# A change to a kernel

A Trainium2 kernel in raw Bass. Each change is traced through the code before it is run; then its result is given, and at the end why.

## The inputs

From the reference program:

~~~python
D_MODEL = 1024
BATCH = 1
SEQ = 1024
DEPTH = 2
GRID_W = 64
CTX_LEN = 256
N_MOD = 6
EPS = 1e-6
ROPE_BASE = 10000.0
QBLK = 128
NEG_INF = -1e30
A_HEADS = 12
A_NOPE = 64
A_ROPE = 32
A_QK = A_NOPE + A_ROPE
A_V = 64
A_Q_LORA = 256
A_KV_LORA = 128
A_IN = A_Q_LORA + A_KV_LORA + A_ROPE
B_GROUPS = 4
B_GDIM = 64
B_WIDTH = B_GROUPS * B_GDIM
EVEN_IN = A_IN + B_WIDTH
EVEN_MIX = A_HEADS * A_V + B_WIDTH
C_HEADS = 12
C_KV_HEADS = 4
C_GROUP = C_HEADS // C_KV_HEADS
C_HDIM = 64
C_WINDOW = 128
C_QW = C_HEADS * C_HDIM
C_KW = C_KV_HEADS * C_HDIM
D_GROUPS = 4
D_GDIM = 64
D_WIDTH = D_GROUPS * D_GDIM
D_WINDOWS = (2, 4, 8, 16)
ODD_IN = C_QW + 2 * C_KW + D_WIDTH
ODD_MIX = C_QW + D_WIDTH
D_FF = 2816
CONV_W = 3
N_EVEN = (DEPTH + 1) // 2
N_ODD = DEPTH // 2
kernel_name = 'hybrid_mla_fnet_swa_pool_dit'
_drawn_inputs = setup_inputs
def setup_inputs(seed: int = 0) -> dict:
    key = jax.random.key(seed)
    ks = iter(jax.random.split(key, 32))
    D = D_MODEL
    def nrm(shape, scale):
        return jax.random.normal(next(ks), shape, jnp.float32) * scale
    def gain(shape):
        return 1.0 + nrm(shape, 0.02)
    return {
        'x': nrm((BATCH, SEQ, D), 1.0),
        'c': nrm((BATCH, D), 1.0),
        'ctx': nrm((BATCH, CTX_LEN, D), 1.0),
        'c_ctx': nrm((D,), 1.0),
        'mod_w': nrm((DEPTH, D, N_MOD * D), 0.5 * D ** -0.5),
        'mod_b': nrm((DEPTH, N_MOD * D), 0.01),
        'norm1_g': gain((DEPTH, D)),
        'norm2_g': gain((DEPTH, D)),
        'mla_w_in': nrm((N_EVEN, D, EVEN_IN), D ** -0.5),
        'mla_cq_g': gain((N_EVEN, A_Q_LORA)),
        'mla_ckv_g': gain((N_EVEN, A_KV_LORA)),
        'mla_w_uq': nrm((N_EVEN, A_Q_LORA, A_HEADS * A_QK), A_Q_LORA ** -0.5),
        'mla_w_ukv': nrm((N_EVEN, A_KV_LORA, A_HEADS * (A_NOPE + A_V)), A_KV_LORA ** -0.5),
        'mla_q_g': gain((N_EVEN, A_QK)),
        'mla_k_g': gain((N_EVEN, A_QK)),
        'fnet_w': nrm((N_EVEN, B_GROUPS, B_GDIM, B_GDIM), B_GDIM ** -0.5),
        'even_w_out': nrm((N_EVEN, EVEN_MIX, D), EVEN_MIX ** -0.5),
        'win_w_in': nrm((N_ODD, D, ODD_IN), D ** -0.5),
        'win_q_g': gain((N_ODD, C_HDIM)),
        'win_k_g': gain((N_ODD, C_HDIM)),
        'win_sink': nrm((N_ODD, C_KV_HEADS, C_GROUP), 0.5),
        'pool_w': nrm((N_ODD, D_GROUPS, D_GDIM, D_GDIM), D_GDIM ** -0.5),
        'pool_scale': 0.5 + nrm((N_ODD, D_WIDTH), 0.1),
        'odd_w_out': nrm((N_ODD, ODD_MIX, D), ODD_MIX ** -0.5),
        'ffn_up': nrm((DEPTH, D, 2 * D_FF), D ** -0.5),
        'ffn_conv_w': nrm((DEPTH, CONV_W, 2 * D_FF), CONV_W ** -0.5),
        'ffn_conv_b': nrm((DEPTH, 2 * D_FF), 0.01),
        'ffn_down': nrm((DEPTH, D_FF, D), D_FF ** -0.5),
    }
def setup_inputs(seed=0):
    import zlib
    import numpy as np
    out = dict(_drawn_inputs(seed))
    spreads = {}
    factors = {'ctx': 3.727,
     'mod_b': 4.363,
     'norm1_g': 8.0,
     'norm2_g': 6.51,
     'mla_cq_g': 8.0,
     'mla_ckv_g': 8.0,
     'mla_q_g': 8.0,
     'mla_k_g': 8.0,
     'win_q_g': 8.0,
     'win_k_g': 8.0,
     'win_sink': 8.0,
     'pool_scale': 4.642,
     'ffn_conv_b': 8.0}
    for name, (base, spread) in spreads.items():
        noise = np.random.default_rng([zlib.crc32(name.encode()), seed]).standard_normal(out[name].shape)
        drawn = base * np.exp(spread * noise) if base else spread * noise
        out[name] = __import__('jax').numpy.asarray(drawn.astype(out[name].dtype))
    for name, factor in factors.items():
        out[name] = (out[name] * factor).astype(out[name].dtype)
    return out
~~~

## The kernel

This version passes the check below. Parts that the changes do not touch are left out, as marked.

~~~python
from contextlib import ExitStack, contextmanager
from itertools import count
import numpy as np
import concourse.bass as bass
from concourse import mybir
F32 = mybir.dt.float32
BF16 = mybir.dt.bfloat16
F32R = mybir.dt.float32r
ALU = mybir.AluOpType
ACT = mybir.ActivationFunctionType
AX_X = mybir.AxisListType.X
ds = bass.ds
# ... lines 13 to 21 left out
BANK = 512
# ... lines 23 to 93 left out
def program(nc, a, out):
    ctx = ExitStack()
    with ctx:
# ... lines 97 to 122 left out
        def big(off, *shape):
            assert off + int(np.prod(shape)) <= ARENA, (off, shape, ARENA)
            t = nc.alloc_sbuf_tensor_at(f"part{next(parts)}", [P, *shape], F32, offset=BASE + 4 * off, align_bytes=4)
            return t[(slice(None),) * (1 + len(shape))]
# ... lines 127 to 129 left out
        def ps(bank, n, rows=slice(0, P)):
            return PS[rows, bank * BANK:bank * BANK + n]
        ident = cst[:, C_IDENT:C_IDENT + P]
        ones = cst[:, C_ONES:C_ONES + P]
# ... lines 134 to 136 left out
        def input_and_mods(norm, rhs, take):
# ... lines 138 to 164 left out
            with ExitStack() as c2:
# ... lines 166 to 233 left out
                def _(pe):
                    def part(g, k, w):
                        for j in range(4):
                            mm = pe.matmul(ps(MB[g], BANK, slice(32 * j, 32 * j + 32)), sil[:, k, :],
# ... lines 238 to 328 left out
        def split_norm(tag, layer, which, n, uh, ul, lnb, tt1, end=ARENA):
            chunks = [c for c in CH if c[0] < n]
            streams = [x for x in STREAMS if x[0] < n]
            s = {n_: nc.alloc_semaphore(tag + n_) for n_ in ("sq", "sum", "acc", "ln", "rinv", "t", "uh", "ul")}
            acc = big(end - T, T)
            sq = [big(end - (4 - b) * T, T) for b in range(2)]
            tt = [acc, tt1]
            class parts:
                sems = s
                halves = uh, ul
                def square(act, k):
# ... lines 340 to 343 left out
                    act.activation((acc if k == 0 else sq[k % 2])[:, :n], X[:, k, 0:n], ACT.Square)\
                        .then_inc(s["sq"], 1)
                def act_inverse(act):
                    act.wait_ge(s["acc"], 1)
# ... lines 348 to 358 left out
                def pe(pe):
                    pe.wait_ge(s["sum"], KT - 1)
                    for c0, c1 in chunks:
                        mm = pe.matmul(PS[:, c0:c1], ones, acc[:, c0:c1], start=True, stop=True)
                    mm.then_inc(s["acc"], 1)
                def add(dve, k):
# ... lines 365 to 367 left out
                    dve.tensor_tensor(acc[:, :n], acc[:, :n], sq[k % 2][:, :n], ALU.add).then_inc(s["sum"], 1)
# ... lines 369 to 389 left out
        class Chunked:
            def __init__(self, tag, layer, which, n, seq, u, sq, acc, tt, banks):
                self.s = {n_: nc.alloc_semaphore(tag + n_) for n_ in ("sq", "sum", "acc", "ln", "rinv", "t", "uh", "ul")}
# ... lines 393 to 398 left out
                self.acc = big(acc, T)
# ... lines 400 to 404 left out
            def square(self, act, i):
# ... lines 406 to 410 left out
                act.activation(self.sq[i % 2][:, :hi - lo] if m else self.acc[:, lo:hi], X[:, m, lo:hi], ACT.Square)\
                    .then_inc(self.s["sq"], 1)
            def add(self, dve, i):
# ... lines 414 to 419 left out
                dve.tensor_tensor(self.acc[:, lo:hi], self.acc[:, lo:hi], self.sq[i % 2][:, :hi - lo], ALU.add)\
                    .then_inc(self.s["sum"], 1)
            def total(self, pe, c):
                lo, hi = self.chunks[c]
                pe.wait_ge(self.s["sum"], self.adds(self.pieces(c)[-1]))
                pe.matmul(ps(self.banks[c], hi - lo), ones, self.acc[:, lo:hi], start=True, stop=True)\
                    .then_inc(self.s["acc"], 1)
            def inverse(self, act, c):
                lo, hi = self.chunks[c]
                act.wait_ge(self.s["acc"], c + 1)
                act.activation(self.acc[:, lo:hi], ps(self.banks[c], hi - lo), ACT.Ln, bias=eps[:, 0:1], scale=1.0 / D)\
                    .then_inc(self.s["ln"], 1)
                act.wait_ge(self.s["ln"], c + 1)
                act.activation(self.acc[:, lo:hi], self.acc[:, lo:hi], ACT.Exp, scale=-0.5).then_inc(self.s["rinv"], 1)
# ... lines 434 to 440 left out
            def apply(self, dve, c, hook=None, start=0, end=KT):
# ... lines 442 to 451 left out
                for k in range(start, end):
# ... lines 453 to 455 left out
                    dve.scalar_tensor_tensor(out=self.tt[j % 2][:, :hi - lo], in0=X[:, k, lo:hi],
                                             scalar=gsc[:, (2 * self.layer + self.which) * KT + k, v:v + 1],
                                             in1=self.acc[:, lo:hi], op0=ALU.mult, op1=ALU.mult).then_inc(self.s["t"], 1)
# ... lines 459 to 641 left out
                s = {f"{n_}{b}": sem(f"{tag}{n_}{b}") for n_ in ("mm", "taken") for b in range(2)}
# ... lines 643 to 764 left out
        def ffn_seven(layer, norm, ahead, after=None, nxt=None, stored=None):
# ... lines 766 to 772 left out
            with ExitStack() as c2:
# ... lines 774 to 824 left out
                if CONTEXT:
                    QK = [(0, 4), (4, 8), (8, 12), (12, 16), (16, 19), (19, 22)]
                    down_at = [(x, x + BANK) for x in (38464, 40512, 18432, 19456, 36416)]
                else:
                    QK = [(0, 6), (6, 12), (12, 17), (17, 22)]
                    down_at = [(11264, 15360), (T_AT, T_AT + 6 * P), (30720, 30720 + 6 * P), (32768, 32768 + 6 * P)]
                NQ, NB, QW = len(QK), len(down_at), (QK[0][1] - QK[0][0]) * P
# ... lines 832 to 864 left out
                s = {n_: sem(tag + n_) for n_ in
                     ("cw", "wa0", "wa1", "wb0", "wb1", "T", "hi", "lo", "first", "plain", "phi", "plo", "mm", "p1", "m", "u3",
                      "c22", "c21", "c12", "cen", "left", "conv", "silu", "mul", "st", "ur", "rec", "S", "shi", "slo",
                      "wdh", "wdl", "wq", "acc", "gh", "gl")
                     + tuple(f"wd{j}" for j in range(NB)) + tuple(f"g{k}" for k in range(FT))}
# ... lines 870 to 903 left out
                def _(sp):
# ... lines 905 to 916 left out
                    def down(e):
                        if e >= NB:
                            sp.wait_ge(s["wq"], e - NB + 1)
# ... lines 920 to 928 left out
                        sp.dma_start(wd[e % NB][:, :(k1 - k0) * P], a["w_down"][layer][m][:, k0 * P:k1 * P])\
                            .then_inc(s[f"wd{e % NB}"], 16)
# ... lines 931 to 934 left out
                    def result(c, m):
                        sp.wait_ge(s["acc"], KT * c + m + 1)
# ... lines 937 to 950 left out
                    def with_context():
# ... lines 952 to 962 left out
                        for e in range(NQ * KT * NCH):
# ... lines 964 to 972 left out
                            q = e - (NQ * (2 * KT - 1) + NB)
# ... lines 974 to 1055 left out
                def _(pe):
# ... lines 1057 to 1088 left out
                    def plain(p):
                        at_least(pe, "conv", 2 * (p - 1))
                        for i, (_, at_) in enumerate(EVEN):
                            pe.wait_ge(s["plo"], quarter(p, i))
                            for j in range(HALF):
                                cols = slice(j * P, (j + 1) * P)
# ... lines 1095 to 1099 left out
                    def pair(p):
                        b = p % 2
                        at_least(pe, "conv", 2 * (p - 1))
                        for i, (x, b_) in enumerate(PRODUCTS):
# ... lines 1104 to 1106 left out
                            for j in range(HALF):
                                if p == F and i in (1, 2, 3, 6):
                                    pe.wait_ge(s["slo"], HALF * (i - 1 if i < 4 else 3) + j + 1)
                                cols = slice(j * P, (j + 1) * P)
# ... lines 1111 to 1127 left out
                    def down(e):
                        c, m, (k0, k1) = piece(e)
                        if k0 == 0:
                            if c:
                                pe.wait_ge(s["acc"], KT * (c - 1) + m + 1)
# ... lines 1133 to 1137 left out
                        for k in range(k0, k1):
# ... lines 1139 to 1146 left out
                            cols = slice((k - k0) * P, (k - k0 + 1) * P)
                            mm = three(down_bank(c, m), wdh[e % NB][:, cols], wdl[e % NB][:, cols], *x, k == 0, k == FT - 1)
# ... lines 1149 to 1157 left out
                    for e in range(NQ * KT * NCH):
                        down(e)
                        if after and e == NQ * (2 * KT + 2) + 2:
                            pe.wait_ge(s["acc"], 2 * KT + 2)
                            after.total(pe, 0)
                @block.scalar
                def _(act):
# ... lines 1165 to 1223 left out
                    def down_high(e):
                        j = e % NB
                        act.wait_ge(s[f"wd{j}"], 16 * (e // NB + 1))
# ... lines 1227 to 1291 left out
                    def slot(e):
# ... lines 1293 to 1301 left out
                        if 2 * one + 4 <= e < 2 * one + 4 + KT:
                            m = e - 2 * one - 4
                            act.wait_ge(s["acc"], KT + m + 1)
# ... lines 1305 to 1310 left out
                        for m in range(KT - 1):
                            if e == 2 * one + max(14 + 2 * m, 8 + NQ * m):
                                act.wait_ge(s["acc"], 2 * KT + m + 1)
# ... lines 1314 to 1421 left out
                def _(dve):
# ... lines 1423 to 1442 left out
                        dve.tensor_tensor(R1l[j], raw_u(1, 2 * j), raw_u(1, 2 * j + 1), ALU.add).then_inc(s["S"], 1)
                        dve.wait_ge(s["S"], 3 * j + 1)
                        dve.tensor_tensor(R2l[j], R1l[j], raw_u(0, 2 * j), ALU.subtract).then_inc(s["S"], 1)
                        dve.wait_ge(s["S"], 3 * j + 2)
                        dve.tensor_tensor(XC[j], XC[j], wide(R2l[j]), ALU.subtract).then_inc(s["S"], 1)
                    def difference(j):
                        dve.tensor_tensor(R3l[j], raw_u(0, 2 * j), raw_u(1, 2 * j), ALU.subtract).then_inc(s["S"], 1)
# ... lines 1450 to 1498 left out
                    def apply(c, start):
# ... lines 1500 to 1507 left out
                        for k in range(start, KT):
# ... lines 1509 to 1512 left out
                            dve.scalar_tensor_tensor(out=norm.tt[i % 2][:, :BANK], in0=X[:, k, lo:hi],
                                                     scalar=gsc[:, (2 * layer + 1) * KT + k, 0:1],
                                                     in1=norm.acc[:, lo:hi], op0=ALU.mult, op1=ALU.mult)\
# ... lines 1516 to 1519 left out
                    def down_low(e):
                        j = e % NB
# ... lines 1522 to 1529 left out
                    def added(q):
# ... lines 1531 to 1534 left out
                        dve.scalar_tensor_tensor(out=xs, in0=down_bank(c, m), scalar=moda(layer, 5, m, v), in1=xs,
                                                 op0=ALU.mult, op1=ALU.add).then_inc(s["acc"], 1)
                    def context_t(k):
                        if k >= 2:
                            dve.wait_ge(s["xul"], k - 1)
                        dve.scalar_tensor_tensor(out=xt[k % 2], in0=X[:, k, SEQ:T],
                                                 scalar=gsc[:, (2 * layer + 1) * KT + k, 1:2],
                                                 in1=norm.acc[:, SEQ:T], op0=ALU.mult, op1=ALU.mult).then_inc(s["xt"], 1)
# ... lines 1543 to 1633 left out
                    def next_t(k):
# ... lines 1635 to 1639 left out
                        dve.scalar_tensor_tensor(out=after.tt[k % 2][:, :hi - lo], in0=X[:, k, lo:hi],
                                                 scalar=gsc[:, (2 * after.layer + after.which) * KT + k, 0:1],
                                                 in1=after.acc[:, lo:hi], op0=ALU.mult, op1=ALU.mult).then_inc(after.s["t"], 1)
# ... lines 1643 to 1793 left out
        def latents_and_fourier(loaded):
# ... lines 1795 to 1814 left out
            COS, SIN, NYQ = slice(0, HALF), slice(HALF, 2 * HALF), slice(2 * HALF, 2 * HALF + 1)
            parts = [((0, 1), 256, W_CQG), ((2,), 128, W_CKVG)]
            with ExitStack() as c2:
                s = {n: sem("lf_" + n) for n in
                     ("w", "df", "dc", "sq", "acc", "ln", "rinv", "u", "v", "vc", "zero", "eo", "fw", "fwc",
# ... lines 1820 to 1838 left out
                def _(act):
# ... lines 1840 to 1844 left out
                    for i, (tiles, width, _) in enumerate(parts):
                        act.wait_ge(s["acc"], tiles[-1] + 1)
# ... lines 1847 to 1865 left out
                def _(pe):
# ... lines 1867 to 1872 left out
                    for i, (tiles, _, _) in enumerate(parts):
                        for t_ in tiles:
                            pe.wait_ge(s["sq"], n + 1)
                            for c, (lo, hi) in enumerate(CH):
                                mm = pe.matmul(ps(3 * i + c, hi - lo), ones, sq[:, n, lo:hi],
                                               start=(t_ == tiles[0]), stop=(t_ == tiles[-1]))
                            mm.then_inc(s["acc"], 1)
# ... lines 1880 to 1900 left out
                    for p in range(2):
                        mm = pe.matmul(ps(6, 2 * P, slice(0, 1))[:, p * P:(p + 1) * P], H[:, 4 + p, HALF:HALF + 1],
# ... lines 1903 to 1917 left out
                    for lo, hi in CH:
                        bank = 6 + lo // BANK if lo < SEQ else 5
                        mm = pe.matmul(ps(bank, hi - lo, slice(0, A_QK)), rot0[:, 1, :], SK[0:A_QK, lo:hi],
# ... lines 1921 to 1930 left out
                    for p in range(2):
# ... lines 1932 to 1934 left out
                        mm = pe.matmul(ps(5, 2)[:, p:p + 1], AMID[0:1, p * P:(p + 1) * P], ones[0:1, 0:1],
# ... lines 1936 to 1946 left out
                def _(dve):
# ... lines 1948 to 1964 left out
                    dve.tensor_copy(AMID[0:1, :], ps(6, 2 * P, slice(0, 1))).then_inc(s["abc"], 1)
# ... lines 1966 to 1997 left out
        def heads0(src, loaded):
# ... lines 1999 to 2008 left out
            qh, ql, kh, kl = [halves(kind) for kind in ("qh", "ql", "kh", "kl")]
# ... lines 2010 to 2013 left out
            acc = [Xf[:, n * T:(n + 1) * T] for n in range(2)]
# ... lines 2015 to 2029 left out
            NU = 11
            NA = NU - 1
# ... lines 2032 to 2034 left out
            OB, RB, TB = 3, 4, 6
            MB = [RB, TB, RB + 1]
            NB = [5, 7]
# ... lines 2038 to 2041 left out
            with ExitStack() as c2:
                s = {n: sem("h0_" + n) for n in
                     ("one", "one1", "pad", "pad1", "S", "P", "PV", "raw", "rawc",
                      "sq", "nt", "ln", "rinv", "t1", "ts", "ta", "out", "hi", "lo", "cast", "vs", "mx", "mc", "mn", "mrow",
                      "mr", "o", "bc", "lnr", "rs", "fin", "ad")}
# ... lines 2047 to 2058 left out
                def finish(dve, h, tile, half):
                    dve.wait_ge(s["rs"], h + 1)
                    for n, (lo, w) in enumerate(((0, BANK), (BANK, BANK), (SEQ, P), (SEQ + P, P))):
                        rows_, at = slice(64 * (n % 2), 64 * (n % 2) + 64), BANK * (n // 2)
# ... lines 2063 to 2095 left out
                def _(pool):
                    for n, x in enumerate((kh[0], kl[0], qh[0], ql[0])):
# ... lines 2098 to 2101 left out
                    def values(p):
                        at_least(pool, "PV", NU * (p - 1))
# ... lines 2104 to 2111 left out
                    def add(h, u):
                        ac, p = acc[h % 2], pr[u % 3]
                        pool.wait_ge(s["P"], NS * h + min(2 * u + 2, NS))
                        if u == 1:
                            at_least(pool, "bc", h - 1)
                            op = pool.tensor_tensor(ac[:, 0:SEQ], pr[0][:, :], p[:, :], ALU.add)
                        elif u < 10:
                            pool.wait_ge(s["ad"], NA * h + u - 1)
                            op = pool.tensor_tensor(ac[:, 0:SEQ], ac[:, 0:SEQ], p[:, :], ALU.add)
                        else:
                            op = pool.tensor_tensor(ac[:, SEQ:T], p[:, 0:CTX], p[:, CTX:2 * CTX], ALU.add)
                        op.then_inc(s["ad"], 1)
# ... lines 2124 to 2126 left out
                    for h in range(A_HEADS):
                        for u in range(1, NU):
# ... lines 2129 to 2135 left out
                def _(pe):
                    def three(out, b, keys, lo, hi):
                        pe.matmul(out, kh[b][:, keys], qh[b][:, lo:hi], start=True, stop=False)
                        pe.matmul(out, kh[b][:, keys], ql[b][:, lo:hi], start=False, stop=False)
                        return pe.matmul(out, kl[b][:, keys], qh[b][:, lo:hi], start=False, stop=True)
                    def qk(h, b, u):
                        for n in range(2):
                            i = 2 * u + n
                            if u < 10:
# ... lines 2145 to 2151 left out
                                three(ps(i % 3, BANK), b, slice(u * P, (u + 1) * P), n * BANK, (n + 1) * BANK)\
                                    .then_inc(s["S"], 1)
                            else:
                                if n == 0:
                                    at_least(pe, "P", NS * h + i - 2)
                                mm = three(ps(2, BANK)[:, n * CTX:(n + 1) * CTX], b, slice((8 + n) * P, (9 + n) * P), SEQ, T)
                                if n == 1:
                                    mm.then_inc(s["S"], 1)
                    def pv(h, b, u):
# ... lines 2161 to 2165 left out
                        if u < 10:
                            for c in range(2):
                                mm = pe.matmul(ps(OB, BANK, slice(64 * c, 64 * c + 64)), vs[b][:, u, :],
# ... lines 2169 to 2177 left out
                    def spread(h, b):
                        pe.wait_ge(s["ad"], NA * h + NA)
                        ac = acc[b]
                        for c in range(2):
                            pe.matmul(ps(TB + 1, BANK, slice(64 * c, 64 * c + 64)), ones[:, 0:64],
                                      ac[:, c * BANK:(c + 1) * BANK], start=True, stop=True)
                        pe.wait_ge(s["o"], 2 * h + 2)
                        for c in range(2):
                            mm = pe.matmul(PS[64 * c:64 * c + 64, CS:CS + P], ones[:, 0:64],
                                           ac[:, SEQ + c * P:SEQ + (c + 1) * P], start=True, stop=True)
                        mm.then_inc(s["bc"], 1)
                    def project(p, b, use, w):
# ... lines 2190 to 2200 left out
                        if w < 3:
                            mm = pe.matmul(ps(PB[w], hi - lo, slice(0, 64)), wq[b][:, 2 * P:W_QK], H[:, 2, lo:hi],
# ... lines 2203 to 2208 left out
                    def squares(p, w):
# ... lines 2210 to 2213 left out
                        pe.matmul(ps(NB[w % 2], hi - lo, slice(0, A_QK)), ones[0:A_QK, 0:A_QK], src,
                                  start=True, stop=True).then_inc(s["nt"], 1)
                    def step(kind, n, p, b, use):
# ... lines 2217 to 2242 left out
                        if kind == "row":
                            pe.wait_ge(s["mn"], p + 1)
                            for n in range(10):
                                mm = pe.matmul(ps(RB + n // 4, BANK, slice(96, 97))[:, (n % 4) * P:(n % 4 + 1) * P],
                                               mcb[:, n:n + 1], identb[:, :], start=True, stop=True)
                            mm.then_inc(s["mrow"], 1)
                    def head(h, b, use, prep, before):
                        for u in range(NU):
                            if u + 1 < NU:
# ... lines 2252 to 2261 left out
                    for u in range(NU):
# ... lines 2263 to 2273 left out
                def _(act):
                    def project(p, w):
# ... lines 2276 to 2278 left out
                        if w < 3:
                            at_least(act, "out", 6 * p)
                            act.activation(kx[0:64, lo:hi], ps(PB[w], n, slice(0, 64)), ACT.Copy,
                                           scale=sml[0:64, W_G0 + 1:W_G0 + 2]).then_inc(s["rawc"], 1)
                            act.activation(sk[0:64, lo:hi], ps(PB[w], n, slice(0, 64)), ACT.Square).then_inc(s["sq"], 1)
                        else:
                            at_least(act, "nt", 6 * p + w - 1)
                            if w == 5:
                                act.wait_ge(s["ta"], 2 * p + 1)
                                act.activation(raw[1][0:96, :n], ps(PB[w], n, slice(0, 96)), ACT.Copy)\
                                    .then_inc(s["rawc"], 1)
                            act.activation(sq[w % 2][0:96, :n], ps(PB[w], n, slice(0, 96)), ACT.Square)\
                                .then_inc(s["sq"], 1)
                    def inverse(p, w):
# ... lines 2293 to 2296 left out
                        act.activation(lnb[0:96, :n], ps(NB[w % 2], n, slice(0, 96)), ACT.Ln, bias=eps[0:96, 0:1],
                                       scale=1.0 / A_QK).then_inc(s["ln"], 1)
                        act.wait_ge(s["ln"], 6 * p + w + 1)
                        act.activation(ps(NB[w % 2], n, slice(0, 96)), lnb[0:96, :n], ACT.Exp, scale=-0.5)\
                            .then_inc(s["rinv"], 1)
                    def high(p, b, w):
# ... lines 2303 to 2306 left out
                        act.activation((kh if w < 3 else qh)[b][0:96, lo:hi], ps(NB[w % 2], hi - lo, slice(0, 96)), ACT.Copy)\
# ... lines 2308 to 2321 left out
                    def exps(h, b, u):
                        hb, ub = before_buffer(h, u)
                        at_least(act, "PV", NU * hb + ub + 1)
                        at_least(act, "ad", NA * hb + max(ub, 1))
# ... lines 2326 to 2329 left out
                    def head(h, b, prep, before):
                        for u in range(NU):
                            if u + 1 < NU:
# ... lines 2333 to 2348 left out
                        act.wait_ge(s["PV"], NU * h + NU)
# ... lines 2350 to 2352 left out
                    for u in range(NU):
# ... lines 2354 to 2362 left out
                def _(dve):
                    def unit(p, b, w):
# ... lines 2365 to 2367 left out
                        norm_ = ps(NB[w % 2], n, slice(0, 96))
# ... lines 2369 to 2386 left out
                    def turn(p, w):
# ... lines 2388 to 2391 left out
                        dve.scalar_tensor_tensor(out=t1[w % 2][0:96, :n], in0=ps(PB[w], n, slice(0, 96)),
                                                 scalar=sml[0:96, W_G0:W_G0 + 1], in1=rope[0:96, 0, lo:hi],
                                                 op0=ALU.mult, op1=ALU.mult).then_inc(s["t1"], 1)
                        dve.scalar_tensor_tensor(out=raw[w % 2][64:96, :n], in0=ps(PB[w], n, slice(96, P)),
                                                 scalar=sml[96:P, W_G0:W_G0 + 1], in1=rope[96:P, 1, lo:hi],
                                                 op0=ALU.mult, op1=ALU.mult).then_inc(s["ts"], 1)
                    def low(p, b, w):
                        lo, hi = CH[w % 3]
                        h_, l_ = (kh, kl) if w < 3 else (qh, ql)
                        dve.wait_ge(s["hi"], 6 * p + w + 1)
                        dve.tensor_tensor(l_[b][0:96, lo:hi], ps(NB[w % 2], hi - lo, slice(0, 96)),
# ... lines 2403 to 2423 left out
                    for n, x in enumerate((kh[1], kl[1], qh[1], ql[1])):
# ... lines 2425 to 2427 left out
                    def steps(p, b):
                        for u in range(NU):
# ... lines 2430 to 2467 left out
        ffn_seven(0, norm0, ahead0, after=norm10, nxt=ahead1)
# ... lines 2469 to 2545 left out
        def heads1(src):
            free = [[KT * SEQ, O_QK1], [O_Z, ARENA]]
            def take(*shape):
                n = int(np.prod(shape))
                part = next(f for f in free if f[1] - f[0] >= n)
                part[0] += n
                return part[0] - n
            def halves(kind, n, size):
                return [place(f"h1_{kind}{b}", take(size), size) for b in range(n)]
            def plain(*shape):
                return big(take(*shape), *shape)
            QS = 4
            qh, ql = halves("qh", QS, SEQ), halves("ql", QS, SEQ)
            at_pr = [take(2, BANK) for _ in range(3)]
            pr = [big(x, 2, BANK) for x in at_pr]
            rope = [plain(SEQ), MIX1[:, 5, :]]
            ks, kh = halves("ks", 2, T), halves("kh", 2, T)
            acc = [plain(SEQ) for _ in range(2)]
            qb = [plain(SEQ // 2).bitcast(BF16) for _ in range(C_GROUP)]
            kb = [plain(T // 2).bitcast(BF16) for _ in range(2)]
            mc = plain(C_GROUP * 8)
            mcb = plain(C_GROUP * 4).bitcast(BF16)
            s8 = plain(C_HEADS)
            sq = [QK1[:, 1:4:2, SEQ:T], acc[1][:, 0:BANK].rearrange("p (a b) -> p a b", b=CTX)]
            early_b = [acc[0][:, 256 * n:256 * n + 256].bitcast(BF16) for n in range(3)]
            stages = [(place("h1_stage_h", take(2, CTX), 2, CTX),
                       place("h1_stage_l", O_QK1, KT, T)[:, 5:8:2, SEQ:T])]
            for b in range(3):
                stages.append([place(f"h1_stage_{kind}{b}", at_pr[b] + n * BANK, 2, CTX) for n, kind in enumerate("hl")])
            t1, lnb, osb = [X[:, 2 * b:2 * b + 2, SEQ:T] for b in range(3)]
            stage_b = X[:, 6, SEQ:T].bitcast(BF16)
            OB, RB, NB, TB = 3, 4, 6, 7
            FREE = {1: (2, 3), 2: (0, 1)}
            WIN = [(max(t - 1, 0), min(t + 2, 8)) for t in range(8)]
# ... lines 2580 to 2586 stand in the diff
            NP_ = NU * C_GROUP
            UPFRONT = -1
            slots = {}
            def at(pair, side, kind, *what):
                slots.setdefault((max(pair, UPFRONT), side if pair >= 0 else 0), []).append((kind, *what))
            def product(pair, G, w):
                at(pair - 1, 1 if pair > 1 else 0, "sq", G, w)
                at(pair - 1, 1 if pair > 1 else 0, "tn", G, w)
                at(pair, 0, "nt", G, w)
                at(pair, 1, "ro", G, w)
                at(pair + 1, 0, "hi", G, w)
                at(pair + 1, 1, "lo", G, w)
                at(pair + 1, 1, "ca", G, w)
            def upfront():
                def piece(w, *after):
                    for kind, v in after + (("ro", w),) + (("tn", w + 1),) * (w < 3) + (("hi", w), ("lo", w), ("ca", w)):
                        at(UPFRONT, 0, kind, 0, v)
                def first(qts):
                    for qt in qts:
                        at(UPFRONT, 0, "max", 0, 0, qt)
                for kind in ("sq", "nt", "tn"):
                    at(UPFRONT, 0, kind, 0, 0)
                for w in range(3):
                    piece(w, ("sq", w + 1))
                    at(UPFRONT, 0, "nt", 0, w + 1)
                first(range(3))
                piece(3)
                first(range(3, 8))
                at(UPFRONT, 0, "mn", 0, 0)
                at(UPFRONT, 0, "row", 0, 0)
            def maxima(G, jj, places, row):
                for t_, (pair, side) in enumerate(places):
# ... lines 2619 to 2642 left out
            with ExitStack() as c2:
                s = {n: sem("h1_" + n) for n in
                     ("tab0", "tab1", "one", "zero", "pad", "s8", "S", "P", "PV", "sq", "nt", "ln", "rinv",
                      "t1", "ts", "ta", "out", "hi", "lo", "moved", "cast", "rounded", "mx", "mc", "mn", "mrow", "mr", "o", "es",
                      "ad", "bc", "lnr", "rs", "fin")}
# ... lines 2648 to 2653 left out
                def close_act(act):
# ... lines 2655 to 2657 left out
                    r = in_halves(ps(NB, BANK))
# ... lines 2659 to 2661 left out
                def finish(dve, n):
                    G, j = head(n)
                    h = C_GROUP * G + j
                    half = slice(64 * (h % 2), 64 * (h % 2) + 64)
                    dve.wait_ge(s["rs"], n + 1)
                    for c in range(2):
                        rows_ = slice(64 * c, 64 * c + 64)
                        op = dve.tensor_tensor(in_halves(MIX1[half, h // 2, c * BANK:(c + 1) * BANK]), osb[rows_],
                                               in_halves(ps(NB, BANK, rows_)), ALU.mult)
# ... lines 2671 to 2679 left out
                def banks(G, w):
                    return FREE.get(NW * G + w, (NB, TB))
                def max_bank(G, jj, qt):
                    return 2 if (G, jj) == (0, 0) and qt % 2 else RB
                def queries(G, j):
                    return (C_GROUP * G + JS.index(j)) % QS
                def moves(G, w):
                    t_, c = prods[w]
                    b, lo, hi = G % 2, *CH[c]
                    top, bottom = slice(0, 64), slice(64, P)
                    first, second = [], []
                    def query(j, rows_):
                        n = queries(G, j)
                        first.extend((qh[n][half, lo:hi], rows_) for half in (top, bottom))
                        second.append((ql[n][top, lo:hi], rows_))
# ... lines 2695 to 2725 left out
                def _(sp):
# ... lines 2727 to 2730 left out
                    for G in range(C_KV):
                        for w in range(NW):
                            q = NW * G + w
                            m = CH[prods[w][1]][1] - CH[prods[w][1]][0]
                            at_least(sp, "S", 2 * NU * (C_GROUP * G + (-3 if w < 3 else -1)))
# ... lines 2736 to 2740 left out
                                    .then_inc(s["moved"], 16)
                            sp.wait_ge(s["cast"], q + 1)
                            at_least(sp, "mx", 24 * (G - 1) + (8 if w < 3 else 24))
                            for dst, x in rounding(G, w):
                                sp.dma_start(dst, x).then_inc(s["rounded"], 16)
                            sp.wait_ge(s["lo"], q + 1)
                            for dst, rows_ in second:
                                sp.dma_start(in_halves(dst).bitcast(F32), halved(stage_l[rows_], m).bitcast(F32))\
                                    .then_inc(s["moved"], 16)
                            if q > 0:
                                sp.wait_ge(s["rounded"], rounded(q + 1))
                            if q > 1:
                                sp.wait_ge(s["moved"], moved(q + 1))
                    sp.wait_ge(s["t1"], C_KV * (NW - 1))
                    src.first.load(sp, 0)
                @block.gpsimd
                def _(pool):
                    def cast(G, w):
                        m = CH[prods[w][1]][1] - CH[prods[w][1]][0]
                        q = NW * G + w
                        pool.wait_ge(s["hi"], q + 1)
                        at_least(pool, "rounded", rounded(before(q)))
                        pool.tensor_copy(in_halves(rounded_in(q)[:, 0:m]), halved(staged(G, w)[0], m).bitcast(F32)).then_inc(s["cast"], 1)
                    def add(n, u):
                        ac, p = acc[n % 2], pr[u % 3]
                        pool.wait_ge(s["P"], 2 * NU * n + 2 * u + 2)
                        if u == 1:
                            at_least(pool, "bc", n - 1)
                            pool.tensor_tensor(ac.rearrange("p (a b) -> p a b", a=2), pr[0], p, ALU.add)\
                                .then_inc(s["ad"], 1)
                        for c in range(2 if u > 1 else 0):
                            _, q0, q1 = pairs[u][c]
# ... lines 2773 to 2778 stand in the diff
                                cast(*what)
                    def keys(b):
                        pool.memset(kh[b][64:P, :].bitcast(F32), 0.0).then_inc(s["zero"], 1)
                        pool.wait_ge(s["zero"], b + 1)
                        pool.memset(kh[b][64:65, :].bitcast(F32), 1.0).then_inc(s["one"], 1)
                    def queries_pad(n):
                        pool.memset(ql[n][64:P, :].bitcast(F32), 0.0).then_inc(s["one"], 1)
                    for x in (kb[0], qb[2], qb[0], qb[1], kb[1]):
                        pool.memset(x[64:P, :], 0.0).then_inc(s["pad"], 1)
                    pool.wait_ge(s["pad"], 2 + C_GROUP)
                    for kind, *what in steps(UPFRONT, 0):
                        if kind == "ca":
                            w = what[1]
                            cast(*what)
                            pool.wait_ge(s["cast"], w + 1)
                            if w == 0:
                                keys(0)
                            elif w < 3:
                                queries_pad(w - 1)
                            if w < 3:
                                pool.wait_ge(s["one"], w + 1)
                    queries_pad(2)
                    queries_pad(3)
                    keys(1)
                    pool.wait_ge(s["one"], 2 + QS)
                    pool.wait_ge(s["pad"], 2 + C_GROUP)
                    for n in range(C_HEADS):
                        for u in range(NU):
                            add(n, u)
                            casts(NU * n + u, 1)
                @block.tensor
                def _(pe):
                    done = {"nt": 0, "row": 0, "spread": 0, "max": 0}
                    def qk(n, u):
                        G, j = head(n)
                        for c, (kt, q0, q1) in enumerate(pairs[u]):
                            i = 2 * NU * n + 2 * u + c
                            w = (q1 - q0) * P
                            at_least(pe, "P", i - 2)
                            if u == 0 and c == 0:
                                pe.wait_ge(s["mr"], n + 1)
                                pe.wait_ge(s["moved"], moved(NW * G + (3 if j == 2 else NW)))
                            ends = [(kt - 1 >= q0 and kt < 8, 0, 0), (kt + 1 < q1 and kt < 8, w - P, 1)]
                            last = [e for e in ends if e[0]]
                            q = queries(G, j)
                            pe.matmul(ps(i % 3, w), ks[G % 2][:, kt * P:(kt + 1) * P], qh[q][:, q0 * P:q1 * P],
                                      start=True, stop=False)
                            mm = pe.matmul(ps(i % 3, w), kh[G % 2][:, kt * P:(kt + 1) * P], ql[q][:, q0 * P:q1 * P],
                                           start=False, stop=not last)
                            for e in last:
                                mm = pe.matmul(ps(i % 3, w)[:, e[1]:e[1] + P], identb[:, :], maskb[:, e[2], :],
                                               start=False, stop=(e is last[-1]))
                            mm.then_inc(s["S"], 1)
                    def value(n, u, unit, c, lo, hi, stop):
                        G, _ = head(n)
                        kt, q0, _ = pairs[u][unit]
                        return pe.matmul(ps(OB, BANK, slice(64 * c, 64 * c + 64))[:, (lo - 4 * c) * P:(hi - 4 * c) * P],
                                         V1[:, kt, G, :], pr[u % 3][:, unit, (lo - q0) * P:(hi - q0) * P],
                                         start=(kt == 8), stop=stop)
                    def pv(n, u):
                        pe.wait_ge(s["P"], 2 * NU * n + 2 * u + 2)
                        if u == 0:
                            at_least(pe, "o", n)
                        (_, a0, a1), (_, b0, b1) = pairs[u]
                        value(n, u, 0, 0, a0, min(a1, 4), False)
                        mm = value(n, u, 1, 1, max(b0, 4), b1, False)
                        if a1 > 4:
                            value(n, u, 1, 0, b0, 4, True)
                            mm = value(n, u, 0, 1, 4, a1, True)
                        mm.then_inc(s["PV"], 1)
                    def spread(n):
# ... lines 2850 to 2861 stand in the diff
                        t_, c = prods[w]
                        lo, hi = CH[c]
                        q = NW * G + w
                        pe.wait_ge(s["sq"], q + 1)
                        at_least(pe, "lo", q if q > 3 else max(q - 2, 0))
                        at_least(pe, "fin", done["spread"])
                        nb, tb = banks(G, w)
                        m = hi - lo
                        mm = pe.matmul(in_halves(ps(nb, m)), bones, halved(square_in(q), m), start=True, stop=True)
                        if c < 2:
                            mm = pe.matmul(ps(tb, m), rot1[:, 1 - t_, :], QK1[:, 2 * G + t_, lo:hi],
                                           start=True, stop=True)
                        mm.then_inc(s["nt"], 1)
                        done["nt"] += 1
                    def maximum(G, jj, qt):
                        pe.wait_ge(s["rounded"], rounded(NW * G + (2 if jj == 0 and qt < 3 else 3 if jj == 0 else 4 if qt < 4 else 5)))
                        if (G, jj, qt) == (0, 0, 0):
                            pe.wait_ge(s["lo"], 2)
                            pe.wait_ge(s["pad"], 2 + C_GROUP)
                        done["max"] += 1
                        at_least(pe, "mc", done["max"] - (2 if (G, jj) == (0, 0) else 1))
                        at_least(pe, "mr", done["row"])
                        rb = max_bank(G, jj, qt)
                        q = qb[JS[jj]][:, qt * P:(qt + 1) * P]
                        k = kb[G % 2]
                        lo, hi = WIN[qt]
                        nk = (hi - lo) * P
                        pe.matmul(ps(rb, BANK)[:, CTX:BANK], q, k[:, SEQ:T], start=True, stop=True)
                        pe.matmul(ps(rb + 1, nk), q, k[:, lo * P:hi * P], start=True, stop=False)
                        if qt > 0:
                            mm = pe.matmul(ps(rb + 1, P), identb[:, :], maskb[:, 0, :], start=False, stop=(qt == 7))
                        if qt < 7:
                            mm = pe.matmul(ps(rb + 1, nk)[:, nk - P:nk], identb[:, :], maskb[:, 1, :],
                                           start=False, stop=True)
                        mm.then_inc(s["mx"], 1)
                    def rows(G, jj):
                        R = C_GROUP * G + jj
                        pe.wait_ge(s["mn"], R + 1)
                        at_least(pe, "mc", done["max"])
                        at_least(pe, "mr", R)
                        for m in range(8):
                            mm = pe.matmul(ps(RB + m // 4, BANK, slice(64, 65))[:, (m % 4) * P:(m % 4 + 1) * P],
                                           mcb[:, 8 * jj + m:8 * jj + m + 1], identb[:, :], start=True, stop=True)
                        mm.then_inc(s["mrow"], 1)
                        done["row"] += 1
                    def side(pair, which):
                        for kind, *what in steps(pair, which):
                            if kind == "nt":
                                norms(*what)
                            elif kind == "max":
                                maximum(*what)
                            elif kind == "row":
                                rows(*what)
                    side(UPFRONT, 0)
                    pe.wait_ge(s["one"], 2 + QS)
                    qk(0, 0)
                    for n in range(C_HEADS):
                        for u in range(NU):
                            if u + 1 < NU:
# ... lines 2921 to 2927 stand in the diff
                            side(NU * n + u, 1)
                    pe.wait_ge(s["fin"], C_HEADS - 1)
                    spread(C_HEADS - 1)
                @block.scalar
                def _(act):
                    done = {"rinv": 0, "rs": 0}
                    def square(G, w):
                        t_, c = prods[w]
                        lo, hi = CH[c]
                        q = NW * G + w
                        at_least(act, "nt", q - 1 if q < 4 else q)
                        act.activation(halved(square_in(q), hi - lo), in_halves(QK1[:, 2 * G + t_, lo:hi]), ACT.Square)\
                            .then_inc(s["sq"], 1)
                    def inverse(G, w):
                        lo, hi = CH[prods[w][1]]
                        m = hi - lo
                        q = NW * G + w
                        act.wait_ge(s["nt"], q + 1)
                        at_least(act, "rinv", q)
                        at_least(act, "rs", done["rs"])
                        done["rinv"] += 1
                        nb, _ = banks(G, w)
                        act.activation(halved(lnb, m), in_halves(ps(nb, m)), ACT.Ln, bias=eps[:, 0:1],
                                       scale=1.0 / C_HD).then_inc(s["ln"], 1)
                        act.wait_ge(s["ln"], q + 1)
                        act.activation(in_halves(ps(nb, m)), halved(lnb, m), ACT.Exp, scale=-0.5)\
                            .then_inc(s["rinv"], 1)
                    def high(G, w):
                        m = CH[prods[w][1]][1] - CH[prods[w][1]][0]
                        q = NW * G + w
                        act.wait_ge(s["out"], q + 1)
# ... lines 2959 to 2962 left out
                    def row(G, jj):
                        act.wait_ge(s["mrow"], C_GROUP * G + jj + 1)
                        act.activation(ql[(C_GROUP * G + jj) % QS][64:65, :], PS[64:65, RB * BANK:RB * BANK + SEQ],
# ... lines 2966 to 2976 left out
                    def attend(n, u):
                        pair = NU * n + u
                        at_least(act, "PV", pair - 2)
                        m, v = divmod(pair - 3, NU)
                        if pair >= 3:
                            at_least(act, "ad", NA * m + (1 if v < 2 else 2 * v - 1))
                        for c, (_, q0, q1) in enumerate(pairs[u]):
                            i = 2 * pair + c
                            w = (q1 - q0) * P
                            act.wait_ge(s["S"], i + 1)
                            act.activation(pr[u % 3][:, c, :w], ps(i % 3, w), ACT.Exp, scale=C_SCALE)\
                                .then_inc(s["P"], 1)
                    def inverse_sum(n):
                        act.wait_ge(s["bc"], n + 1)
                        at_least(act, "rs", n)
                        at_least(act, "rinv", done["rinv"])
                        done["rs"] += 1
                        r = in_halves(ps(NB, BANK))
                        act.activation(lnb, r, ACT.Ln).then_inc(s["lnr"], 1)
                        act.wait_ge(s["lnr"], n + 1)
                        act.activation(r, lnb, ACT.Exp, scale=-1.0).then_inc(s["rs"], 1)
                    def end(n):
                        G, j = head(n)
                        h = C_GROUP * G + j
                        act.wait_ge(s["PV"], NU * (n + 1))
                        at_least(act, "fin", n)
                        act.activation(osb, in_halves(ps(OB, BANK)), ACT.Copy).then_inc(s["o"], 1)
                        at_least(act, "bc", n)
                        act.activation(ql[n % QS][96:97, :], ql[n % QS][64:65, :].bitcast(F32), ACT.Exp, scale=C_SCALE,
                                       bias=sml[64:65, W_SINK + h:W_SINK + h + 1]).then_inc(s["es"], 1)
                    side(UPFRONT, 0)
                    attend(0, 0)
                    for n in range(C_HEADS):
                        for u in range(NU):
                            if u + 1 < NU:
# ... lines 3012 to 3018 stand in the diff
                            if (n, u) in AHEAD:
                                if AHEAD[n, u] == 3:
                                    act.wait_ge(s["fin"], C_HEADS - 3)
                                if AHEAD[n, u] == 4:
                                    act.wait_ge(s["fin"], C_HEADS - 1)
                                src.high(act, AHEAD[n, u])
                            if (n, u) == (C_HEADS - 2, 4):
                                src.first.high(act, 0)
                        end(n)
                @block.vector
                def _(dve):
                    def turn(G, w):
                        t_, c = prods[w]
                        lo, hi = CH[c]
                        m = hi - lo
                        if c == 2:
                            return
                        at_least(dve, "out", NW * G + w)
                        if G == 0 and w < 3:
                            dve.wait_ge(s[f"tab{c}"], 32)
                        dve.scalar_tensor_tensor(out=halved(t1, m), in0=in_halves(QK1[:, 2 * G + t_, lo:hi]),
                                                 scalar=sml[:, W_G1 + 1 - t_:W_G1 + 2 - t_],
                                                 in1=in_halves(rope[0][:, lo:hi]), op0=ALU.mult, op1=ALU.mult)\
                            .then_inc(s["t1"], 1)
                    def rotated(G, w):
                        t_, c = prods[w]
                        lo, hi = CH[c]
                        m = hi - lo
                        q = NW * G + w
                        r = (NW - 1) * G + w - (w > 1)
                        nb, tb = banks(G, w)
                        norm_ = in_halves(ps(nb, m))
# ... lines 3051 to 3105 left out
                    for n in range(C_HEADS):
                        for u in range(NU):
                            if u == 2 and n:
                                finish(dve, n - 1)
                            side(NU * n + u, 0)
                            side(NU * n + u, 1)
# ... lines 3112 to 3216 left out
~~~

## The check

Each version is built for the chip and then run in the instruction-level simulator with its race detector on. The run must end, and the outputs must be finite and agree with the reference within bounds. A version can fail by a data race, a semaphore race, a deadlock, NaN or inf, wrong values, a read of memory that it has not written, or a refusal by the build. The simulator fills memory that was never written with NaN and refuses most reads of bytes that still belong to an earlier tile.

## Change 1, to the kernel above

~~~diff
--- before.py
+++ after.py
@@ -2580,7 +2580,7 @@
             pairs = [[(8, 0, 4), (8, 4, 8)], [(9, 0, 4), (9, 4, 8)]]
             pairs += [[(t, *WIN[t]), (7 - t, *WIN[7 - t])] for t in range(4)]
             NU = len(pairs)
-            NA = 9
+            NA = 10
             JS = [2, 0, 1]
             prods = [(0, 0), (0, 2), (0, 1), (1, 0), (1, 1)]
             NW = len(prods)
@@ -2773,6 +2773,12 @@
                             pool.wait_ge(s["ad"], NA * n + 2 * u - 3 + c)
                             pool.tensor_tensor(ac[:, q0 * P:q1 * P], ac[:, q0 * P:q1 * P], p[:, c, 0:(q1 - q0) * P],
                                                ALU.add).then_inc(s["ad"], 1)
+                        if u == NU - 1:
+                            pool.wait_ge(s["es"], n + 1)
+                            pool.wait_ge(s["ad"], NA * n + NA - 1)
+                            pool.tensor_tensor(ac[96:97, :], ac[96:97, :], ql[n % QS][96:97, :].bitcast(F32), ALU.add)\
+                                .then_inc(s["ad"], 1)
+                            pool.wait_ge(s["ad"], NA * (n + 1))
                     def casts(pair, side):
                         for kind, *what in steps(pair, side):
                             if kind == "ca":
@@ -2850,12 +2856,8 @@
                         at_least(pe, "out", done["nt"])
                         pe.wait_ge(s["ad"], NA * (n + 1))
                         for c in range(2):
-                            pe.matmul(ps(NB, BANK, slice(64 * c, 64 * c + 64)), ones[:, 0:64],
-                                      acc[n % 2][:, c * BANK:(c + 1) * BANK], start=True, stop=False)
-                        pe.wait_ge(s["es"], n + 1)
-                        for c in range(2):
-                            mm = pe.matmul(ps(NB, BANK, slice(64 * c, 64 * c + 64)), ones[96:97, 0:64],
-                                           ql[n % QS][96:97, c * BANK:(c + 1) * BANK].bitcast(F32), start=False, stop=True)
+                            mm = pe.matmul(ps(NB, BANK, slice(64 * c, 64 * c + 64)), ones[:, 0:64],
+                                           acc[n % 2][:, c * BANK:(c + 1) * BANK], start=True, stop=True)
                         mm.then_inc(s["bc"], 1)
                         done["spread"] += 1
                     def norms(G, w):
@@ -2921,7 +2923,7 @@
                                 qk(n, u + 1)
                             elif n + 1 < C_HEADS:
                                 qk(n + 1, 0)
-                            if u == 1 and n:
+                            if u == 2 and n:
                                 spread(n - 1)
                             side(NU * n + u, 0)
                             pv(n, u)
@@ -3012,7 +3014,7 @@
                                 attend(n, u + 1)
                             elif n + 1 < C_HEADS:
                                 attend(n + 1, 0)
-                            if u == 1 and n:
+                            if u == 2 and n:
                                 inverse_sum(n - 1)
                             side(NU * n + u, 0)
                             side(NU * n + u, 1)
~~~

### Trace

1. The hunks, in order.
 - `NA = 9` becomes `NA = 10`. It scales `s["ad"]` counts in `add`, `spread` and `attend`.
 - Pool `add` gains, at `u == NU - 1`, waits on `es` and `ad`, one add of `ql[n % QS][96:97]` into `ac[96:97]`, and a closing wait.
 - `spread` loses the `es` wait and the one-row matmuls. Its two matmuls into `ps(NB, ...)` now carry `stop=True`.
 - PE calls `spread(n - 1)` at `u == 2` instead of 1.
 - ACT calls `inverse_sum(n - 1)` at `u == 2` instead of 1.

2. Is 10 the right count? `pairs` has 2 + 4 entries, so NU = 6. Pool increments `ad` once at u=1 and twice at each of u=2..5, which is 9, and the new add makes 10.
 - n=0: u=2 waits 1 and 2, u=3 waits 3 and 4, and u=5 waits 7 and 8. The sink add waits `NA * n + NA - 1` = 9 and leaves 10.
 - n=5: the base is 50, the sink waits 59 and leaves 60.
 - n=11: it waits 119 and leaves 120, and `spread(11)` waits 120.
 Only Pool increments `ad`, in chain order, so the counts fit.

3. `attend` gates reuse of the three `pr` slots by `NA * m + (1 if v < 2 else 2 * v - 1)`. For v=5 this is 10m+9, the last `pr` read of head m, since the sink add reads no `pr`. For v=3 it is 10m+5, the second add of u=3. For v=0 at m=n+1 it is 10(n+1)+1, the u=1 add that reads `pr[0]`. Every formula still names the add that frees the slot.

4. Is the new operand legal? Both inputs and the output are [1, 1024] in SBUF starting at partition 96, with `ql` bitcast to F32 just as the removed matmul did. No PSUM is touched, which matters because the Trainium skill's PSUM page bars GpSimd from it. `ac` is `plain(SEQ)`, 1024 columns, and `ql` has SEQ columns, so the shapes agree.

5. Who writes the bytes? Row 96 of `ql[n % QS]` comes from `act.activation(ql[n % QS][96:97, :], ...).then_inc(s["es"], 1)` in `end(n)`. Pool waits `es` at n+1, the count of that increment. Row 96 of `ac` is written by the nine chain adds, and `wait_ge(s["ad"], NA * n + NA - 1)` covers them. Columns 0 to 1023 are all set at u=1. The read is ordered and initialised.

6. Can row 96 be overwritten while Pool reads it? The next sink write there is `end(n+4)`, behind `at_least(act, "bc", n)` with n+4, so `spread(n+3)` has completed. That spread waited for `ad` 10(n+4), beyond head n's sink add. `row` writes only partition 64, and the `second` DMA for queries writes `ql[n][top]`, partitions 0 to 63. `queries_pad` runs on Pool before the heads and is waited on through `one`. `qk` only reads `ql`.

7. Arithmetic: `ones[:, 0:64]` contracts all 128 partitions of `acc`, so the sink value enters each column once, as the removed one-row product did. Each output half opens and closes its own group with start and stop, on quadrants 0-1 for c=0 and 2-3 for c=1. The `first_mm` clear of one does not reach the other.

8. Removed wait: `spread` no longer waits on `es`. Its wait on `ad` at NA*(n+1) implies the sink add, which waited for `es`. The `ql` read left with its matmul.

9. Is there a cycle through the new `es` wait? Pool at (n,5) stalls until `end(n)`.
 - `end(n)` needs `PV` 6(n+1), `fin` n and `bc` n.
 - `pv(n,5)` needs the exps of pair 6n+5. Those need `PV` and `ad` counts reached earlier.
 - Ahead of `pv(n,5)` PE issues `qk(n+1,0)`, needing `mr` n+2 and `moved`. Could these need the cast at pair 6n+5, now stuck behind Pool? A product's cast waits on its `hi`. ACT reaches `side(6n+5, 0)` only after `attend(n+1, 0)`, which waits on the `S` of that same `qk`. A dependency there would already be circular in the passing order, so such casts lie in earlier pairs.
 - ACT's `attend(n+1,0)` needs `ad` 10n+5, done at u=3.
 - `fin` n comes from `finish(n-1)` at DVE u=2 of head n, and `bc` n from `spread(n-1)` at PE u=2 of head n. Both precede u=5.
 The chain `add(n,5)` chunks, `pv(n,5)`, `end(n)`, sink add, `spread(n)` runs one way.

10. Does ACT side work before `end(n)` need the stuck cast? The norms of successive q > 3 wait on the previous `lo`, which spaces products over pairs, and `product` puts `hi` at side 0 with its own `ca` at side 1. The further waits in `high` (2959 to 2962) are left out. No printed line makes ACT wait on a cast of the same pair.

11. Moved `spread`, in head n+1: PE does `qk(n+1,3)`, then `spread(n)`. ACT does `attend(n+1,3)`, needing `PV` 6n+7 (done at u=0) and `ad` 10(n+1)+1. Pool reaches that after the sink add, and its u=1 add needs only `bc` n. ACT then runs `inverse_sum(n)`, and DVE runs `finish(n)` at its own `u == 2`, unchanged. No engine waits on a later item of its own.

12. Does bank NB clash, as norms may use it? `norms` waits `fin` at done["spread"] and `spread` waits `out` at done["nt"], counters kept in PE issue order. ACT's `rinv`/`rs` pair does the same. A norm at u=1 now precedes `spread`, and its `ro` stands at u=1 on DVE, before `finish`. A norm at u=2 follows `spread`, while DVE finishes before that side. All three engines agree on the order, and `lnb` is guarded likewise.

13. `acc[n % 2]` is rewritten by `add(n+2, 1)`, which waits `bc` n+1, meaning `spread(n)` is done. The later spread keeps that wait true. After the loop PE waits `fin` 11, produced in head 11 at u=2, then runs `spread(11)`.

14. `AHEAD` waits `fin` 9 and 11 on ACT. An entry 3 at (9,1) or 4 at (11,1) would now stand before the `inverse_sum` that feeds it. The keys are in left-out lines, so this cannot be charged as a fault.

15. Weighing: counts, bytes, banks and the new wait all close. The riskiest new access is Pool's read of `ql[n % QS][96:97]`, closed by `pool.wait_ge(s["es"], n + 1)`, with later overwrite barred through `bc`. The remaining doubt is a hang through hidden slot tables or `AHEAD` keys. The forecast is a pass.

Verdict before the run: it passes the check (chance of passing: 84 in 100).

### Result

The version passed the check. It also gave the right result on a Trainium2 chip.

## Why change 1 passed

A near version failed with a data race:

~~~text
RaceCondition: Serialization hazard (Pool instruction with Q7 core 0 reading SBUF partitions 96-111 then Pool instruction with Q7 core 6 reading SBUF partitions 96-111): the earlier instruction is Pool instruction #322 and engine Pool is only synchronized with Pool instructions through #321 when the current instruction issues; two Q7 cores both reading, or both writing, the same 16 SBUF partitions at the same time can corrupt data and hang the Pool engine (seen on trn2 hardware). Make the Pool engine wait for the earlier instruction's completion before it issues the current one.
Earlier instruction:
[cut]
~~~

From that version to this one:

~~~diff
--- before.py
+++ after.py
@@ -2779,4 +2779,5 @@
                             pool.tensor_tensor(ac[96:97, :], ac[96:97, :], ql[n % QS][96:97, :].bitcast(F32), ALU.add)\
                                 .then_inc(s["ad"], 1)
+                            pool.wait_ge(s["ad"], NA * (n + 1))
                     def casts(pair, side):
                         for kind, *what in steps(pair, side):
~~~

The riskiest place is the Pool queue around the sink add, not its data. In a Pool instruction the Q7 cores count from the operand's start partition. The `ac[96:97, :]` add starts at 96, so core 0 reads partitions 96-111. The full-height adds and casts around it start at 0, so core 6 serves those partitions. The Trainium skill's GPSIMD page says consecutive Pool instructions are no barrier between Q7 cores; the message adds that two cores reading the same 16 partitions at once can corrupt data and hang the engine.

Two waits bracket the add. `pool.wait_ge(s["ad"], NA * n + NA - 1)` holds it until the chain adds complete, and `pool.wait_ge(s["ad"], NA * (n + 1))` holds whatever Pool issues next until the add itself completes.

The near version lacks only that second wait. Its message names core 0 reading 96-111 in #322, then core 6 reading the same. #322 is likely the sink add; the later one is a cast or the next head's u=1 add, which the message as printed does not say. Pool knew completion only through #321. The kernel before the change had no such neighbour, since PE added the sink with `ones[96:97, 0:64]`. The message and the GPSIMD page agree that issue order alone does not hold the cores apart; the count from the start partition rests on the message, since the page gives core k partitions 16k to 16k+15.

The trace in hindsight. The forecast was right, but no step tested the closing wait's purpose. Step 1 only lists "a closing wait", and step 15 puts the main risk on the `es` read. The core clash at partitions 96-111 was never raised. Steps 5 and 6 soundly order the data, and steps 2 and 3 count `ad` correctly.

Step 11 is false in "its u=1 add needs only `bc` n": `add(n+1, 1)` also waits `P` at 12(n+1) + 4, and for u=1 of head n+1 ACT issues those exps before its `inverse_sum(n)`, so the conclusion stands.

Step 10 met left-out lines in `high`, and step 14 left-out `AHEAD` keys. The pass settles both hang doubts for the simulator, and the chip run gave the right result.

To carry over. When a Pool instruction on a slice starting above partition 0 is put among full-height Pool instructions, map the Q7 cores from each start partition and check for a completion wait both before and after it, even where both only read.
